# A change to a kernel

A Trainium2 kernel in raw Bass. Each change is traced through the code before it is run; then its result is given, and at the end why.

## The inputs

From the reference program:

~~~python
D_MODEL = 1024
BATCH = 1
SEQ = 512
DEPTH = 4
N_MIXERS = 3
HEAD_DIM = 64
N_HEADS = D_MODEL // HEAD_DIM
Q_BLOCK = 128
NSA_KV_GROUPS = 4
NSA_CMP_LEN = 32
NSA_CMP_STRIDE = 16
NSA_CMP_HIDDEN = 256
NSA_SEL_LEN = 64
NSA_TOP_N = 16
NSA_WINDOW = 512
NSA_IN_DIM = N_HEADS * HEAD_DIM + 6 * NSA_KV_GROUPS * HEAD_DIM + 3 * N_HEADS
SB_IN_DIM = 3 * N_HEADS * HEAD_DIM
SWA_KV_HEADS = 2
SWA_WINDOW = 128
SWA_IN_DIM = (N_HEADS + 2 * SWA_KV_HEADS) * HEAD_DIM
D_FF = 2816
CONV_WIDTH = 3
RMS_EPS = 1e-6
NEG_INF = -1e30
SEL_FORCE = 1e4
N_NSA_LAYERS = (DEPTH + 2) // 3
N_SB_LAYERS = (DEPTH + 1) // 3
N_SWA_LAYERS = DEPTH // 3
kernel_name = "hybrid_nsa_stickbreak_swasink_convffn"
_drawn_inputs = setup_inputs
def setup_inputs(seed: int = 0) -> dict:
    key = jax.random.key(seed)
    ks = jax.random.split(key, 20)
    f32 = jnp.float32
    hd = N_HEADS * HEAD_DIM
    def nrm(k, shape, fan_in):
        return jax.random.normal(k, shape, f32) * fan_in ** -0.5
    return {
        'x': jax.random.normal(ks[0], (BATCH, SEQ, D_MODEL), f32),
        'norm_g': 1.0 + 0.1 * jax.random.normal(ks[1], (DEPTH, 4, D_MODEL), f32),
        'nsa_w_in': nrm(ks[2], (N_NSA_LAYERS, D_MODEL, NSA_IN_DIM), D_MODEL),
        'nsa_cmp_pos': 0.1 * jax.random.normal(ks[3], (N_NSA_LAYERS, 2, NSA_CMP_LEN, HEAD_DIM), f32),
        'nsa_cmp_w1': nrm(ks[4], (N_NSA_LAYERS, 2, NSA_CMP_LEN * HEAD_DIM, NSA_CMP_HIDDEN), NSA_CMP_LEN * HEAD_DIM),
        'nsa_cmp_w2': nrm(ks[5], (N_NSA_LAYERS, 2, NSA_CMP_HIDDEN, HEAD_DIM), NSA_CMP_HIDDEN),
        'nsa_w_out': nrm(ks[6], (N_NSA_LAYERS, hd, D_MODEL), hd),
        'sb_w_in': nrm(ks[7], (N_SB_LAYERS, D_MODEL, SB_IN_DIM), D_MODEL),
        'sb_w_out': nrm(ks[8], (N_SB_LAYERS, hd, D_MODEL), hd),
        'swa_w_in': nrm(ks[9], (N_SWA_LAYERS, D_MODEL, SWA_IN_DIM), D_MODEL),
        'swa_sinks': 0.5 * jax.random.normal(ks[10], (N_SWA_LAYERS, N_HEADS), f32),
        'swa_w_out': nrm(ks[11], (N_SWA_LAYERS, hd, D_MODEL), hd),
        'ffn_w_up': nrm(ks[12], (DEPTH, D_MODEL, 2 * D_FF), D_MODEL),
        'ffn_conv_w': nrm(ks[13], (DEPTH, CONV_WIDTH, 2 * D_FF), CONV_WIDTH),
        'ffn_conv_b': 0.02 * jax.random.normal(ks[14], (DEPTH, 2 * D_FF), f32),
        'ffn_w_down': nrm(ks[15], (DEPTH, D_FF, D_MODEL), D_FF),
    }
def setup_inputs(seed=0):
    import zlib
    import numpy as np
    out = dict(_drawn_inputs(seed))
    spreads = {}
    factors = {}
    for name, (base, spread) in spreads.items():
        noise = np.random.default_rng([zlib.crc32(name.encode()), seed]).standard_normal(out[name].shape)
        drawn = base * np.exp(spread * noise) if base else spread * noise
        out[name] = jnp.asarray(drawn.astype(out[name].dtype))
    for name, factor in factors.items():
        out[name] = (out[name] * factor).astype(out[name].dtype)
    return out
~~~

## The kernel

This version passes the check below. Parts that the changes do not touch are left out, as marked.

~~~python
from contextlib import ExitStack
import numpy as np
import concourse.bass as bass
from concourse import mybir
F32 = mybir.dt.float32
F32R = mybir.dt.float32r
ALU = mybir.AluOpType
ACT = mybir.ActivationFunctionType
AX_X = mybir.AxisListType.X
P = 128
D = 1024
T = 512
DC = D // P
TC = T // P
TH = T // 2
DEPTH = 4
H = 16
DH = 64
G = 4
R = H // G
# ... lines 21 to 23 left out
CMP_LEN, CMP_STRIDE, CMP_HID = 32, 16, 256
N_CMP = (T - CMP_LEN) // CMP_STRIDE + 1
NB = 32
# ... lines 27 to 31 left out
AHEAD = 3
# ... lines 33 to 42 left out
MIX_UNITS = {"nsa": 28, "sb": 24, "swa": 10}
class Marks:
    def __init__(self, sem, start=0):
        self.sem, self.n, self.off, self.first = sem, start, None, start
    def then(self, ins):
        ins.then_inc(self.sem, 1)
        self.n += 1
        return self.n if self.off is None else self.off + self.n
    def enter(self, i, per):
        self.off, self.first, self.per = i * per, self.n, per
# ... lines 53 to 60 left out
        self.kinds = kinds
# ... lines 62 to 64 left out
        for kind in kinds:
# ... lines 66 to 80 left out
def hybrid_layers(nc, ins, out, kinds=KIND):
    plan = Plan(kinds)
    base0 = (nc.sbuf_base + 63) // 64 * 64
    with ExitStack() as ctx:
        def sem(name):
            return ctx.enter_context(nc.semaphore(name))
        K = 1024
        A_ = 96 * K
        T_ = 184 * K
        class Space:
            def __init__(self, start, end):
                self.at, self.end = start, end
            def __call__(self, name, shape, dt):
                size = int(np.prod(shape[1:])) * (2 if dt == mybir.dt.bfloat16 else 4)
                t = nc.alloc_sbuf_tensor_at(name, shape, dt, offset=base0 + self.at)
                self.at += (size + 31) // 32 * 32
                assert self.at <= self.end, (name, self.at, self.end)
                return t
# ... lines 99 to 139 left out
        evac_v = sem("evac_v")
        evac_s = sem("evac_s")
        ones_set = sem("ones_set")
        v_chain = sem("v_chain")
# ... lines 144 to 174 left out
        for kind in kinds:
# ... lines 176 to 178 left out
        def panel_free(pe, p, i=None, step=0):
            if p >= 2:
                pe.wait_ge(evac_v, at(i, step, v_after[p - 1]))
                if s_after[p - 1]:
                    pe.wait_ge(evac_s, s_after[p - 1])
        def bank(p, o):
            return psum[:, 4 * (p % 2) + o, :]
# ... lines 186 to 189 left out
        def load_units(sp, w, first, u0, count, done=0):
# ... lines 191 to 207 left out
        def split_lo(dve, u, i=None):
            if u >= plan.units:
                return
            dve.wait_ge(hi_done, at(i, 4, u + 1))
            nc.vector.tensor_tensor(w_lo[:, u % RING, :], w_raw[:, u % RING, :],
                                    w_hi[:, u % RING, :].bitcast(F32), ALU.subtract).then_inc(split_done, 1)
# ... lines 214 to 231 left out
        def unit_products(pe, p, u, xhi, xlo, first, last, i=None):
            pe.wait_ge(split_done, at(i, 4, u + 1))
            unit_matmuls(p, u, xhi, xlo, first, last, bank_done if last else None)
        def unit_matmuls(p, u, xhi, xlo, first, last, by_bank=None):
# ... lines 236 to 290 left out
        def x_panel(pe, p, u0, n, i=None, step=0, turn=4, ready=None, banks=None, before=None):
# ... lines 292 to 489 left out
        def act_ffn_panel(act, l, p, i, steps):
# ... lines 491 to 493 left out
            if 0 in steps:
                if i is None or p == 0:
                    act.wait_ge(conv_landed, 32 * (l + 1))
                for q in (0, 1, 2, 3):
# ... lines 498 to 500 left out
                    nc.scalar.activation(cv[:, o, :], xo[:, o, 2:T + 2], ACT.Identity, bias=conv_b[:, bass.ds(cc, 1)],
                                         scale=conv_w[:, 2, bass.ds(cc, 1)]).then_inc(tap_done, 1)
# ... lines 503 to 506 left out
            if 2 in steps:
                for a in range(2):
                    act.wait_ge(prod_done, n2 + (a + 1))
                    nc.scalar.activation(ah[:, bass.ds(col + a, 1), :], cv[:, 2 + a, :], ACT.Copy).then_inc(ah_done, 1)
        def dve_ffn_panel(dve, ch, l, p, i, steps):
# ... lines 512 to 515 left out
            if 0 in steps:
# ... lines 517 to 519 left out
                for q in range(4):
# ... lines 521 to 523 left out
                    nc.vector.tensor_tensor(xo[:, o, 2:T + 2], bank(pp, o), rb[:], ALU.mult).then_inc(xo_done, 1)
                dve.wait_ge(xo_done, n4 + 4)
                dve.sem_inc(evac_v, 1)
            for a in range(2):
                if 1 + a in steps:
# ... lines 529 to 534 left out
                    for o, m in zip((a, 2 + a), marks):
                        cc = col + (a + FC * (o // 2))
                        dve.wait_ge(v_chain, m)
                        nc.vector.scalar_tensor_tensor(
                            cv[:, o, :], xo[:, o, 0:T], conv_w[:, 0, bass.ds(cc, 1)], cv[:, o, :], ALU.mult, ALU.add).then_inc(conv_done, 1)
            if 3 in steps:
                for a in range(2):
                    dve.wait_ge(ah_done, n2 + (a + 1))
                    nc.vector.tensor_tensor(al[:, bass.ds(col + a, 1), :], cv[:, 2 + a, :],
                                            ah[:, bass.ds(col + a, 1), :].bitcast(F32), ALU.subtract).then_inc(a_ready, 1)
        def pool_ffn(pool, l):
            with pool.Fori(0, UP_PANELS) as i:
                for a in range(2):
                    pool.wait_ge(silu_done, i * 2 + (2 * UP_PANELS * l + a + 1))
                    pool.wait_ge(conv_done, i * 4 + (4 * UP_PANELS * l + 2 * a + 2))
                    nc.gpsimd.tensor_tensor(cv[:, 2 + a, :], cv[:, a, :], cv[:, 2 + a, :], ALU.mult).then_inc(prod_done, 1)
# ... lines 551 to 569 left out
        def split_hi8(act, u, i):
            act.wait_ge(raw_landed[u % RING], i * 32 + 16 * (u // RING + 1))
            act.wait_ge(units_done, i * 8 + (u - RING + 1))
            nc.scalar.activation(w_hi[:, u % RING, :], w_raw[:, u % RING, :], ACT.Copy).then_inc(hi_done, 1)
        def split_lo8(dve, u, i):
            dve.wait_ge(hi_done, i * 8 + (u + 1))
            nc.vector.tensor_tensor(w_lo[:, u % RING, :], w_raw[:, u % RING, :],
                                    w_hi[:, u % RING, :].bitcast(F32), ALU.subtract).then_inc(split_done, 1)
# ... lines 578 to 609 left out
        seen = tail(2816, "seen", [P, TC])
        soft = Space(t_start, t_start + 16 * K + 256)
        sp_ = soft("scores", [P, 4, T], F32)
        pt = soft("pt", [P, 2, T], F32)
        tb_at = soft.at
        stats = Space(tb_at, soft.end)("stats", [P, 4, TC, H], F32)
        ns = Space(A_, T_)
        kh = [ns(f"kh{b}", [P, G, T], F32R) for b in range(1)]
        kl = [ns(f"kl{b}", [P, G, T], F32R) for b in range(1)]
# ... lines 619 to 621 left out
        qt = ns("qt", [P, DC, T], F32)
        vt = [ns(f"v{b}", [P, TC, G, DH + 1], F32) for b in range(2)]
        o_at = ns.at
        ot = ns("o", [P, TC, D], F32)
        u2_at = ns.at
# ... lines 627 to 641 left out
        for c, start in ((0, t_start), (1, o_at)):
            xcf.append(Space(start, start + 8 * K)(f"xcf{c}", [P, 16, G, N_CMP], F32))
            xcl.append(Space(start, start + 8 * K)(f"xcl{c}", [P, 16, G, N_CMP], F32R))
            xch.append(Space(start + 8 * K, start + 16 * K)(f"xch{c}", [P, 16, G, N_CMP], F32R))
        ktmp = Space(u2_at, u2_at + 4 * K)("ktmp", [P, 2, T], F32)
        hs = Space(o_at, o_at + 8 * K)
# ... lines 648 to 655 stand in the diff
        sv_t = sbs("sv_t", [P, TC, D], F32)
        sb_t = Space(t_start, t_start + 16 * K + 256)
        keep = sb_t("keep", [P, 4, T], F32)
# ... lines 659 to 682 left out
        xcf_done = sem("xcf_done")
        xch_done = sem("xch_done")
        xc_ready = sem("xc_ready")
# ... lines 686 to 691 stand in the diff
        ckv_ready = sem("ckv_ready")
        cs_done = sem("cs_done")
        cb_done = sem("cb_done")
        ca_done = sem("ca_done")
        ce_done = sem("ce_done")
        cp_ready = sem("cp_ready")
        ct_done = sem("ct_done")
        cpt_ready = sem("cpt_ready")
        co_done = sem("co_done")
        co_ready = sem("co_ready")
        qh_done = sem("qh_done")
        qs_ready = sem("qs_ready")
        s_done = sem("s_done")
# ... lines 705 to 711 left out
        om_done = sem("om_done")
        oa_done = sem("oa_done")
        ott_done = sem("ott_done")
# ... lines 715 to 721 stand in the diff
        sb_before = [sum(x == "sb" for x in kinds[:l]) for l in range(len(kinds))]
        SB_TILES = 5 * H // 2
        nsa_before = [sum(x == "nsa" for x in kinds[:l]) for l in range(len(kinds))]
# ... lines 725 to 730 stand in the diff
        def sp_mixer(sp, l, kind):
            u0 = plan.mix_u[l]
            j = sum(x == kind for x in kinds[:l])
            first, w = MIX_UNITS[kind], ins[kind + "_in"]
            load_units(sp, w, first * j, u0, 4, 0 if l else AHEAD)
# ... lines 736 to 747 left out
            load_units(sp, w, first * j + 4, u0 + 4, first - 4)
            load_units(sp, ins[kind + "_out"], OUT_UNITS * j, plan.out_u[l], OUT_UNITS)
        def three(out, lh, ll, rh, rl, start, stop, **kw):
# ... lines 751 to 757 stand in the diff
                u = us[j]
                pe.wait_ge(split_done, u + 1)
                wh = w_hi[:, u % RING, :].rearrange("p (k c) -> p k c", k=2)
# ... lines 761 to 766 stand in the diff
                    for t in range(TC):
                        tok = slice(t * P, (t + 1) * P)
                        mm = three(bank(p, 2 + t // 2)[:, 256 * (t % 2):256 * (t % 2) + 256], xh[:, c, tok], xl[:, c, tok],
                                   wh[:, k, 256:512], wl[:, k, 256:512], c == 0 and t % 2 == 0, c == DC - 1,
                                   skip_group_check=True)
                mm.then_inc(units_done, 1)
        def act_k(act, l, b, c0, n_o, rep=1):
            for o in range(n_o):
                act.wait_ge(kt_done, kc_before[l] + c0 + o + 1)
                for a in range(2):
                    g = 2 * o + a
                    src = ktmp[64 * a:64 * a + 64, o, :].unsqueeze(1).to_broadcast([64, rep, T])
                    for e in (a, 1 - a):
# ... lines 780 to 786 stand in the diff
                    s_ = slice(64 * a, 64 * a + 64)
                    gs_ = slice(g * rep, (g + 1) * rep)
                    m = ch.then(nc.vector.tensor_tensor(kl[b][s_, gs_, :], ktmp[s_, o, :].unsqueeze(1).to_broadcast([64, rep, T]),
                                                        kh[b][s_, gs_, :].bitcast(F32), ALU.subtract))
                dve.wait_ge(v_chain, m)
                for a in range(2):
                    g = 2 * o + a
                    s_, d_ = slice(64 * a, 64 * a + 64), slice(64 * (1 - a), 64 * (1 - a) + 64)
                    gs_ = slice(g * rep, (g + 1) * rep)
                    x = nc.vector.tensor_copy(kl[b][d_, gs_, :], kl[b][s_, gs_, :].bitcast(F32))
                x.then_inc(k_ready, 1)
        def dve_q(dve, ch, l, half, p, u_end, scale, dst, banks=None):
            if banks is None:
                dve.wait_ge(units_done, u_end)
            for o in range(4):
                if banks is not None and o < 3:
                    dve.wait_ge(banks, 3 * sum(x == "swa" for x in kinds[:l]) + o + 1)
# ... lines 804 to 807 left out
            dve.wait_ge(v_chain, m)
            dve.sem_inc(evac_v, 1)
            dve.sem_inc(q_done, 1)
# ... lines 811 to 814 left out
        def dve_k(dve, ch, l, b, p, u_end, n_o):
            dve.wait_ge(units_done, u_end)
            for o in range(n_o):
                nc.vector.tensor_tensor(ktmp[:, o, :], bank(p, o), rb[:], ALU.mult).then_inc(kt_done, 1)
        def act_v(act, ch, b, p, u_end):
            act.wait_ge(units_done, u_end)
            for t in range(TC):
                m = ch.then(nc.scalar.activation(vt[b][:, t, :, 0:DH],
                                                 bank(p, 2 + t // 2)[:, 256 * (t % 2):256 * (t % 2) + 256].rearrange("p (g d) -> p g d", d=DH),
                                                 ACT.Copy, scale=rt[:, t:t + 1]))
            act.wait_ge(s_chain, m)
            act.sem_inc(evac_s, 1)
            act.sem_inc(v_ready, 1)
        def windows(kind):
            if kind == "nsa":
                return [(0, i + 1) for i in range(TC)]
            return [(max(i - 1, 0), min(i + 1, 2)) for i in range(TC)]
# ... lines 832 to 838 stand in the diff
            ahead()
            if late:
                late()
            for it in range(G - 1):
                turn(it, True)
            turn(G - 1, False)
        def pe_attention(pe, l, kind, panel=None):
            tl = tiles(kind)
            n = len(tl)
            s0, h0 = 4 * jobs_before[l], heads_before[l]
            def scores(it, s):
                w, s_ = s // n, s % n
                b, r, i, k0, nk = tl[s_]
                if i == TC - 1 and b == 0:
# ... lines 853 to 862 stand in the diff
                nc.tensor.matmul(out_, lhs, kh[b][:, kg, cols].rearrange("p o t -> p (o t)"), start=True, stop=False)
                nc.tensor.matmul(out_, lhs, kl[b][:, kg, cols].rearrange("p o t -> p (o t)"), start=False, stop=True).then_inc(s_done, 1)
            def turn(it, more):
                def transposes(s):
                    b, r, i, k0, nk = tl[s]
                    pe.wait_ge(exp_done, it * n + (s0 + s + 1))
                    if s >= 2:
                        pe.wait_ge(*copied(s0, it * n + s - 2))
# ... lines 871 to 873 left out
                def values(s):
                    b, r, i, k0, nk = tl[s]
                    pe.wait_ge(*copied(s0, it * n + s))
# ... lines 877 to 891 left out
            def ahead():
# ... lines 893 to 896 left out
        def dve_attention(dve, ch, l, kind, late=None):
            tl = tiles(kind)
            n, nb = len(tl), (2 if kind == "nsa" else 1)
            s0, h0, j0, oa0 = 4 * jobs_before[l], heads_before[l], jobs_before[l], oa_before[l]
            def queries(it, r):
# ... lines 902 to 909 stand in the diff
                job = s % n // 4
                dve.wait_ge(s_done, it * n + (s0 + s + 1))
                if s >= 4:
                    dve.wait_ge(t_done, it * n + (s0 + s - 3))
                away = dist[:, T - nk * P:T] if kind == "nsa" else dist[:, 2 * P - nk * P:2 * P]
                c = 4 * job + i
                x = nc.vector.tensor_tensor_reduce(out=sp_[:, s % 4, 0:nk * P], in0=psum[:, half_of(l, s % 4), 0:nk * P], in1=away,
                                                   scale=slope(R * (it + w) + r), scalar=lowest(it, w, r) if kind == "swa" else 3e38,
# ... lines 918 to 921 left out
            def turn(it, more):
                def output(job, steps):
# ... lines 924 to 926 left out
                    if 0 in steps:
                        dve.wait_ge(pv_done, it * n + (1 + s0 + 4 * job + 4))
# ... lines 929 to 934 left out
                    if 1 in steps:
                        dve.wait_ge(v_chain, mark[0])
                        mark[0] = ch.then(nc.vector.reciprocal(cs, rs))
                    if 2 in steps and kind == "nsa":
                        dve.wait_ge(v_chain, mark[0])
                        gate = gat[:, :, bass.ds(it * (R * 3) + (3 * r + 1 + b), 1)].rearrange("p t o -> p (t o)")
                        mark[0] = ch.then(nc.vector.tensor_tensor(cs, cs, gate, ALU.mult))
                    if 3 in steps:
                        dve.wait_ge(v_chain, mark[0])
                        bc = cs.unsqueeze(2).to_broadcast([P, TC, DH])
                        if kind == "nsa":
                            dve.wait_ge(oa_done, it * (n // 4) + (OM_FREE + oa0 + job - 1))
                            nc.vector.tensor_tensor(om[:, job % 2, :, :], bk[:, :, 0:DH], bc, ALU.mult).then_inc(om_done, 1)
                        else:
                            nc.vector.tensor_tensor(ot[:, :, bass.ds((it * R + r) * DH, DH)], bk[:, :, 0:DH], bc, ALU.mult).then_inc(om_done, 1)
                mark = [0]
                for s in range(n):
                    job = s // 4 - 1
                    if s % 4 >= 2:
                        nk = tl[s][4]
                        dve.wait_ge(t_done, it * n + (s0 + s + 1))
                        dve.wait_ge(pv_done, it * n + (s0 + s))
                        nc.vector.tensor_copy(pt[:, s % 2, 0:nk * P], psum[:, half_of(l, 4 + s % 2), 0:nk * P]).then_inc(ptv_done, 1)
# ... lines 958 to 961 left out
                    if more or s + 4 < n:
                        biased(it, s + 4)
                    if job >= 0 and s % 4 == 1:
# ... lines 965 to 980 stand in the diff
            tl = tiles(kind)
            n, nb = len(tl), (2 if kind == "nsa" else 1)
            s0, h0, j0 = 4 * jobs_before[l], heads_before[l], jobs_before[l]
            def queries(it, r):
                a = r % 2
# ... lines 986 to 994 stand in the diff
                    job = s // 4
                    c = 4 * job + i
                    act.wait_ge(sm_done, it * n + (s0 + s + 1))
                    nc.scalar.activation(sp_[:, s % 4, 0:nk * P], sp_[:, s % 4, 0:nk * P], ACT.Exp, scale=-1.0,
                                         bias=mins[:, c:c + 1]).then_inc(exp_done, 1)
                    if kind == "swa" and i == 0:
                        act.wait_ge(om_done, it * (n // 4) + (OM_FREE + j0 + job - 1))
                        nc.scalar.activation(esink[:, job % 2, :], mins[:, 4 * job:4 * job + 4], ACT.Exp, scale=1.0,
                                             bias=esink_bias(it, r)).then_inc(es_done, 1)
                def copy(s):
                    nk = tl[s][4]
                    act.wait_ge(t_done, it * n + (s0 + s + 1))
                    act.wait_ge(pv_done, it * n + (s0 + s))
                    nc.scalar.activation(pt[:, s % 2, 0:nk * P], psum[:, half_of(l, 4 + s % 2), 0:nk * P], ACT.Copy).then_inc(pts_done, 1)
                for s in range(n):
# ... lines 1010 to 1027 stand in the diff
            s0, h0, j0, oa0 = 4 * jobs_before[l], heads_before[l], jobs_before[l], oa_before[l]
            def turn(it, more):
                def add(job):
# ... lines 1031 to 1035 left out
                    nc.gpsimd.tensor_tensor(dst, dst, om[:, job % 2, :, :], ALU.add).then_inc(oa_done, 1)
# ... lines 1037 to 1047 left out
        def act_turn_o(act, l, p):
            for c in range(DC):
                act.wait_ge(ott_done, DC * turned_before[l] + c + 1)
                nc.scalar.activation(xh[:, c, :], bank(p + 1, c % 4), ACT.Copy).then_inc(oh_done, 1)
        def dve_turn_o(dve, l, p):
            for c in range(DC):
                dve.wait_ge(oh_done, 8 * l + c + 1)
                nc.vector.tensor_tensor(xl[:, c, :], bank(p + 1, c % 4), xh[:, c, :].bitcast(F32), ALU.subtract).then_inc(o_ready, 1)
# ... lines 1056 to 1076 left out
        def pe_nsa(pe, l):
            k, n, u0, p0 = nsa_before[l], 2 * l, plan.mix_u[l], plan.mix_p[l]
            A, B, S, C, W = p0 + 2, p0 + 3, p0 + 4, p0 + 5, p0 + 6
# ... lines 1080 to 1098 left out
            def queries(j):
                u = u0 + QB_UNITS[j]
                if j == 0:
                    panel_free(pe, B)
                pe.wait_ge(split_done, u + 1)
# ... lines 1104 to 1111 stand in the diff
                        mm = nc.tensor.matmul(bank(C, i)[:, 2 * NB * hp:2 * NB * (hp + 1)], qt[:, hp, i * P:(i + 1) * P],
                                              ck[:, 2 * hp // R, :, :].rearrange("p a n -> p (a n)"), start=True, stop=True,
                                              skip_group_check=True)
                mm.then_inc(cs_done, 1)
            def turned(i):
                pe.wait_ge(cp_ready, 2 * k + i // 2 + 1)
                if i < 2:
                    pe.wait_ge(ca_done, 2 * k + 2)
                else:
                    pe.wait_ge(cpt_ready, TC * k + i - 1)
                for g in range(G):
# ... lines 1123 to 1135 stand in the diff
                if j:
                    hidden(2 * j)
                    hidden(2 * j + 1)
                queries(j)
# ... lines 1140 to 1166 left out
            selected(3)
            cmp_scores(1)
            window(0)
# ... lines 1170 to 1192 stand in the diff
            split_his(act, u0 + 1, 3)
            act_rb(act, ch, n, p0 + 1, True)
            act.wait_ge(mix_landed, 16 * small_before[l])
            nc.scalar.activation(gwh[:], gw[:], ACT.Copy).then_inc(gw_hi, 1)
            split_his(act, u0 + 4, 2)
            for c in range(2):
                act.wait_ge(xcf_done, 2 * k + c + 1)
                nc.scalar.activation(xch[c][:], xcf[c][:], ACT.Copy).then_inc(xch_done, 1)
# ... lines 1201 to 1205 left out
            act.sem_inc(gates_done, 1)
# ... lines 1207 to 1211 left out
            act.sem_inc(evac_s, 1)
            act.sem_inc(hb_done, 1)
            nc.scalar.preload_act_table_set(LN_EXP)
            split_his(act, u0 + 19, 5)
            def exps(half):
                act.wait_ge(ca_done, 2 * k + half + 1)
                v = sp_[:, 2 * half:2 * half + 2, :]
                nc.scalar.activation(v, v, ACT.Exp, scale=-1.0).then_inc(ce_done, 1)
            def mixed(i):
                act.wait_ge(co_done, TC * k + i + 1)
                for q in range(2):
                    m = ch.then(nc.scalar.activation(ot[:, i, 512 * q:512 * q + 512], mix_bank(p0, i, q), ACT.Copy))
                act.wait_ge(s_chain, m)
                act.sem_inc(co_ready, 1)
            exps(0)
            act_v(act, ch, 0, p0 + 4, u0 + 24)
            split_hi(act, u0 + 24 + AHEAD)
            act_k(act, l, 0, 0, 2)
# ... lines 1230 to 1240 stand in the diff
            k, n, u0, p0 = nsa_before[l], 2 * l, plan.mix_u[l], plan.mix_p[l]
            split_los(dve, u0 + 1, 3)
            dve.wait_ge(gw_hi, k + 1)
            nc.vector.tensor_tensor(gwl[:], gw[:], gwh[:].bitcast(F32), ALU.subtract).then_inc(gw_ready, 1)
# ... lines 1245 to 1248 left out
            for c in range(2):
                for o in range(2):
                    for a in range(2):
                        s_ = slice(64 * a, 64 * a + 64)
# ... lines 1253 to 1256 left out
            dve.wait_ge(v_chain, m)
            dve.sem_inc(evac_v, 1)
            dve.wait_ge(mix_landed, 16 * small_before[l])
            for c in range(2):
                for g in range(G):
                    for half in range(2):
                        src = strided(u2, c, g, 8 * half)
                        pb = pos[:, c, 8 * half:8 * half + 8].unsqueeze(2).to_broadcast([P, 8, N_CMP])
                        m = ch.then(nc.vector.tensor_tensor(xcf[c][:, 8 * half:8 * half + 8, g, :], src, pb, ALU.add))
                dve.wait_ge(v_chain, m)
# ... lines 1267 to 1277 stand in the diff
            split_los(dve, u0 + 9, 11)
            dve_q(dve, ch, l, 1, p0 + 3, u0 + 20, -SCALE, qt)
            split_lo(dve, u0 + 20 + AHEAD)
# ... lines 1281 to 1289 left out
            dve.wait_ge(v_chain, m)
            dve.sem_inc(hidv_done, 1)
# ... lines 1292 to 1296 left out
            for a in range(2):
                s_ = slice(64 * a, 64 * a + 64)
                nc.vector.tensor_copy(ck[s_, :, a, 0:N_CMP], bank(p0 + 5, 0)[s_, 0:NX].rearrange("p (g n) -> p g n", g=G))
            for r in range(R):
                s_ = slice(NB * r, NB * r + NB)
                z = nc.vector.tensor_copy(cvb[s_, :, r * DH:(r + 1) * DH], bank(p0 + 5, 1)[s_, 0:G * DH].rearrange("p (g d) -> p g d", g=G))
            m = ch.then(z)
            dve.wait_ge(v_chain, m)
            dve.sem_inc(ckv_ready, 1)
            split_lo(dve, u0 + 23 + AHEAD)
            dve.wait_ge(cb_done, k + 1)
            dve.wait_ge(v_chain, gated)
# ... lines 1309 to 1314 left out
            def lowered(half):
# ... lines 1316 to 1319 left out
                dve.wait_ge(v_chain, m)
                dve.wait_ge(v_chain, ch.then(nc.vector.tensor_reduce(stat(0, half), v, AX_X, ALU.min)))
                nc.vector.tensor_tensor(v, v, spread(0, half), ALU.subtract).then_inc(ca_done, 1)
            def weighted(half):
                v = rows(half)
                dve.wait_ge(ce_done, 2 * k + half + 1)
                dve.wait_ge(v_chain, ch.then(nc.vector.tensor_reduce(stat(0, half), v, AX_X, ALU.add)))
                dve.wait_ge(v_chain, ch.then(nc.vector.tensor_scalar(stat(0, half), stat(0, half), 1e-30, None, ALU.max)))
                dve.wait_ge(v_chain, ch.then(nc.vector.reciprocal(stat(1, half), stat(0, half))))
                dve.wait_ge(v_chain, ch.then(nc.vector.tensor_tensor(stat(3, half), stat(1, half), stat(2, half), ALU.mult)))
# ... lines 1330 to 1358 stand in the diff
            v = t[:, c, g, m0:m0 + 8 * N_CMP]
            return v.rearrange("p (n m) -> p m n", m=8)
        def pool_nsa(pool, l):
            k = nsa_before[l]
# ... lines 1363 to 1366 left out
            nc.gpsimd.memset(hidv[:], 0.0).then_inc(hz_done, 1)
            for i in range(TC):
# ... lines 1369 to 1375 stand in the diff
            first_panel(pe, p0, u0, n)
            pe_rsum(pe, n, p0 + 1, True)
# ... lines 1378 to 1388 left out
                mm.then_inc(units_done, 1)
            def late_queries(first_scores):
# ... lines 1391 to 1397 stand in the diff
                panel_free(pe, p0 + 4)
            pe_attention(pe, l, "swa", late_queries)
            pe_out(pe, l, ot)
        def act_swa(act, ch, l):
# ... lines 1402 to 1406 left out
            for t in range(TC):
                for g in range(SG):
                    src = bank(p0 + 1, 1)[:, t * P + g * DH:t * P + (g + 1) * DH]
                    m = ch.then(nc.scalar.activation(vt[0][:, t, 2 * g:2 * g + 2, 0:DH],
                                                     src.unsqueeze(1).to_broadcast([P, 2, DH]), ACT.Copy, scale=rt[:, t:t + 1]))
            act.wait_ge(s_chain, m)
# ... lines 1413 to 1419 stand in the diff
            act_turn_o(act, l, plan.out_p[l])
            act_out(act, l)
        def dve_swa(dve, ch, l):
# ... lines 1423 to 1430 left out
            dve.wait_ge(kt_done, kc_before[l] + 1)
            dve.sem_inc(evac_v, 1)
# ... lines 1433 to 1435 left out
            dve.wait_ge(v_chain, ch.then(nc.vector.tensor_scalar(neg_sinks[:], sinks[:], -1.0, None, ALU.mult)))
# ... lines 1437 to 1446 left out
        def pe_sb(pe, l):
# ... lines 1448 to 1469 left out
            def scores(s):
                if s >= 4:
                    pe.wait_ge(share_done, n0 + s - 2)
                both = [sb_tile(s), sb_tile(s + 1)]
                for q in range(len(both[0])):
                    for a in range(2):
                        e, i, at_ = both[a][q]
                        s_ = slice(64 * a, 64 * a + 64)
                        mm = nc.tensor.matmul(psum[:, half_of(l, (s + a) % 4), at_:at_ + (i + 1) * P], sq_t[s_, e // 2, i * P:(i + 1) * P],
                                              sk_t[s_, e // 2, 0:(i + 1) * P], start=True, stop=True, skip_group_check=True)
                        if q == len(both[0]) - 1:
                            mm.then_inc(z_done, 1)
# ... lines 1482 to 1520 left out
        def act_sb(act, ch, l):
# ... lines 1522 to 1525 left out
            def values(half):
                act.wait_ge(units_done, u0 + 20 + 4 * half)
                for t in range(TC):
                    m = ch.then(nc.scalar.activation(sv_t[:, t, 512 * half:512 * half + 512], bank(p0 + 4 + half, t), ACT.Copy,
                                                     scale=rt[:, t:t + 1]))
                act.wait_ge(s_chain, m)
                act.sem_inc(evac_s, 1)
                act.sem_inc(v_ready, 1)
# ... lines 1534 to 1537 left out
            def sigmoids(s):
# ... lines 1539 to 1541 left out
                nc.scalar.activation(keep[:, s % 4, :], psum[:, half_of(l, s % 4), :], ACT.Sigmoid, scale=-1.0).then_inc(keep_done, 1)
# ... lines 1543 to 1545 left out
            def copy(s):
# ... lines 1547 to 1549 left out
                nc.scalar.activation(wt[:, s % 4, :], psum[:, half_of(l, 4 + s % 2), :], ACT.Copy).then_inc(wt_done, 1)
            def output(c):
                act.wait_ge(spv_done, n0 + 10 * (c // 2 + 1))
                nc.scalar.activation(xh[:, c, :], psum[:, half_of(l, 6 + c % 2), :], ACT.Copy).then_inc(oh_done, 1)
# ... lines 1554 to 1743 left out
def constants():
# ... lines 1745 to 1754 left out
    end = np.arange(N_CMP) * CMP_STRIDE + CMP_LEN - 1
# ... lines 1756 to 1761 left out
def kernel(**inputs):
# ... lines 1763 to 1768 left out
    ins = {k: nc.dram_tensor(k, v.shape, mybir.dt.from_np(v.dtype), kind="ExternalInput").ap() for k, v in arrays.items()}
# ... lines 1770 to 1774 left out
~~~

## The check

Each version is built for the chip and then run in the instruction-level simulator with its race detector on. The run must end, and the outputs must be finite and agree with the reference within bounds. A version can fail by a data race, a semaphore race, a deadlock, NaN or inf, wrong values, a read of memory that it has not written, or a refusal by the build. The simulator fills memory that was never written with NaN and refuses most reads of bytes that still belong to an earlier tile.

## Change 1, to the kernel above

~~~diff
--- before.py
+++ after.py
@@ -648,8 +648,9 @@
         hb = hs("hb", [NX, 2, CMP_HID], F32)
         hid = hs("hid", [P, 2, NX], F32)
         hidv = hs("hidv", [P, 2, G, R, NB], F32)
-        qs = Space(u2_at + 4 * K, u2_at + 8 * K)("qs", [P, 2, T], F32R)
-        om = Space(u2_at, u2_at + 4 * K)("om", [P, 2, TC, DH], F32)
+        late_pt = Space(o_at + 12 * K, o_at + 16 * K)("late_pt", [P, 2, T], F32)
+        qs = Space(u2_at + 4 * K, u2_at + 12 * K)("qs", [P, R, T], F32R)
+        om = Space(tb_at + K, soft.end)("om", [P, 2, TC, DH], F32)
         sbs = Space(A_, T_)
         sq_t = sbs("sq_t", [P, DC, T], F32)
         sk_t = sbs("sk_t", [P, DC, T], F32)
@@ -686,6 +687,9 @@
         kt_done = sem("kt_done")
         kh_done = sem("kh_done")
         k_ready = sem("k_ready")
+        wkh_done = sem("wkh_done")
+        wkx_done = sem("wkx_done")
+        wkl_done = sem("wkl_done")
         v_ready = sem("v_ready")
         hidv_done = sem("hidv_done")
         ckv_done = sem("ckv_done")
@@ -715,7 +719,7 @@
         oh_done = sem("oh_done")
         o_ready = sem("o_ready")
         def half_of(l, k):
-            return k if kinds[l] == "nsa" else k ^ 4
+            return k ^ 4
         JOBS = {"nsa": 2 * H, "swa": H, "sb": 0, None: 0}
         jobs_before = [sum(JOBS[x] for x in kinds[:l]) for l in range(len(kinds) + 1)]
         turned_before = [sum(x in ('nsa', 'swa') for x in kinds[:l]) for l in range(len(kinds))]
@@ -725,6 +729,7 @@
         heads_before = [H * sum(x in ("nsa", "swa") for x in kinds[:l]) for l in range(len(kinds))]
         kvs_before = [sum({"nsa": 2, "swa": 1}.get(x, 0) for x in kinds[:l]) for l in range(len(kinds))]
         kc_before = [sum({"nsa": 4, "swa": 1}.get(x, 0) for x in kinds[:l]) for l in range(len(kinds))]
+        kr_before = [sum({"nsa": 2, "swa": 1}.get(x, 0) for x in kinds[:l]) for l in range(len(kinds))]
         oa_before = [sum({"nsa": 2 * H}.get(x, 0) for x in kinds[:l]) for l in range(len(kinds))]
         smalls = {"nsa": 9, "sb": 1, "swa": 2}
         small_before = [sum(smalls.get(x, 0) for x in kinds[:l + 1]) for l in range(len(kinds))]
@@ -751,7 +756,7 @@
             nc.tensor.matmul(out, lh, rh, start=start, stop=False, **kw)
             nc.tensor.matmul(out, ll, rh, start=False, stop=False, **kw)
             return nc.tensor.matmul(out, lh, rl, start=False, stop=stop, **kw)
-        def kv_panel(pe, p, us, js=range(4)):
+        def kv_panel(pe, p, us, js=range(4), halfway=None):
             if 0 in js:
                 panel_free(pe, p)
             for j in js:
@@ -761,6 +766,8 @@
                 wl = w_lo[:, u % RING, :].rearrange("p (k c) -> p k c", k=2)
                 for k in range(2):
                     c = 2 * j + k
+                    if k and halfway:
+                        halfway()
                     for o in range(2):
                         three(bank(p, o), wh[:, k, o * P:(o + 1) * P], wl[:, k, o * P:(o + 1) * P],
                               xh[:, c, :], xl[:, c, :], c == 0, c == DC - 1)
@@ -780,7 +787,7 @@
                         nc.scalar.activation(kh[b][64 * e:64 * e + 64, g * rep:(g + 1) * rep, :], src, ACT.Copy).then_inc(kh_done, 1)
         def dve_k_low(dve, ch, l, b, c0, n_o, rep=1):
             for o in range(n_o):
-                dve.wait_ge(kh_done, 4 * (kc_before[l] + c0 + o + 1))
+                dve.wait_ge(kh_done, 4 * (kr_before[l] + c0 + o + 1))
                 m = None
                 for a in range(2):
                     g = 2 * o + a
@@ -832,7 +839,7 @@
         def tiles(kind):
             nb = 2 if kind == "nsa" else 1
             win = windows(kind)
-            return [(b, r, i, win[i][0], win[i][1]) for r in range(R) for b in range(nb) for i in reversed(range(TC))]
+            return [(b, r, i, win[i][0], win[i][1]) for b in range(nb) for r in range(R) for i in reversed(range(TC))]
         def copied(s0, s):
             return (pts_done if s % 4 < 2 else ptv_done), s0 // 2 + 2 * (s // 4) + s % 2 + 1
         def heads_loop(engine, ahead, turn, late=None):
@@ -853,10 +860,11 @@
                     pe.wait_ge(qs_ready, it * R + (h0 + R * w + r + 1))
                 if s >= 4:
                     pe.wait_ge(sm_done, it * n + (s0 + s - 3))
-                if kind == "nsa" and it == 0 and s == 4:
-                    pe.wait_ge(k_ready, kc_before[l] + 4)
+                if b and r == 0 and i == TC - 1:
+                    pe.wait_ge(wkl_done, G * nsa_before[l] + it + w + 1)
+                    pe.wait_ge(wkx_done, G * nsa_before[l] + it + w + 1)
                     pe.wait_ge(v_ready, kvs_before[l] + 2)
-                lhs = qs[:, r % 2, i * P:(i + 1) * P]
+                lhs = qs[:, r, i * P:(i + 1) * P]
                 cols = slice(k0 * P, (k0 + nk) * P)
                 out_ = psum[:, half_of(l, s % 4), 0:nk * P]
                 kg = bass.ds(it + w, 1) if w or not isinstance(it, int) else slice(it, it + 1)
@@ -902,8 +910,8 @@
                 a = r % 2
                 s_, d_ = slice(64 * a, 64 * a + 64), slice(64 * (1 - a), 64 * (1 - a) + 64)
                 dve.wait_ge(qh_done, it * R + (h0 + r + 1))
-                nc.vector.scalar_tensor_tensor(qs[d_, r % 2, :], qt[s_, 2 * it + r // 2, :], 1.0 / slope(R * it + r),
-                                               qs[s_, r % 2, :].bitcast(F32), ALU.mult, ALU.subtract).then_inc(qs_ready, 1)
+                nc.vector.scalar_tensor_tensor(qs[d_, r, :], qt[s_, 2 * it + r // 2, :], 1.0 / slope(R * it + r),
+                                               qs[s_, r, :].bitcast(F32), ALU.mult, ALU.subtract).then_inc(qs_ready, 1)
             def biased(it, s):
                 w = s // n
                 b, r, i, k0, nk = tl[s % n]
@@ -965,16 +973,37 @@
                         output(job, (0,))
                     if job >= 0 and s % 4 == 2:
                         output(job, (2,))
-                    r = s // (4 * nb) + 2
-                    if s % (4 * nb) == (5 if nb == 2 else 1) and (more or r < R):
-                        queries(it, r)
+                    if kind == "nsa":
+                        if it == 0 and s in WIN_LOW:
+                            win_low(WIN_LOW.index(s))
+                        if more and s >= 16 and s % 4 == 3:
+                            queries(it + 1, s // 4 - R)
+                    else:
+                        r = s // 4 + 2
+                        if s % 4 == 1 and (more or r < R):
+                            queries(it + r // R, r % R)
                 output(n // 4 - 1, (0, 1, 2, 3))
+            def win_low(x):
+                g, a = x // 2, x // 2 % 2
+                s_, d_ = slice(64 * a, 64 * a + 64), slice(64 * (1 - a), 64 * (1 - a) + 64)
+                if x % 2 == 0:
+                    dve.wait_ge(wkh_done, G * nsa_before[l] + g + 1)
+                    low_mark[0] = ch.then(nc.vector.tensor_tensor(kl[1][s_, g, :], ktmp[s_, g // 2, :], kh[1][s_, g, :].bitcast(F32), ALU.subtract))
+                else:
+                    dve.wait_ge(v_chain, low_mark[0])
+                    nc.vector.tensor_copy(kl[1][d_, g, :], kl[1][s_, g, :].bitcast(F32)).then_inc(wkl_done, 1)
+            low_mark = [0]
             def ahead():
                 queries(0, 0)
                 queries(0, 1)
+                if late and kind == "nsa":
+                    late()
                 for s in range(4):
                     biased(0, s)
-            heads_loop(dve, ahead, turn, late)
+                if kind == "nsa":
+                    queries(0, 2)
+                    queries(0, 3)
+            heads_loop(dve, ahead, turn, late if kind == "swa" else None)
             if kind == "nsa":
                 dve.wait_ge(oa_done, OM_FREE + oa0 + 2 * H)
         def act_attention(act, l, kind, late=None):
@@ -986,9 +1015,9 @@
                 s_ = slice(64 * a, 64 * a + 64)
                 if kind == "swa" and R * it + r == H // 2:
                     act.wait_ge(q_done, qn_before[l] + 2)
-                if r >= 2:
-                    act.wait_ge(s_done, it * n + (s0 + 4 * nb * (r - 1)))
-                nc.scalar.activation(qs[s_, r % 2, :], qt[s_, 2 * it + r // 2, :], ACT.Copy, scale=1.0 / slope(R * it + r)).then_inc(qh_done, 1)
+                if it:
+                    act.wait_ge(s_done, it * n + (s0 - n + 4 * R * (nb - 1) + 4 * (r + 1)))
+                nc.scalar.activation(qs[s_, r, :], qt[s_, 2 * it + r // 2, :], ACT.Copy, scale=1.0 / slope(R * it + r)).then_inc(qh_done, 1)
             def turn(it, more):
                 def exps(s):
                     b, r, i, k0, nk = tl[s]
@@ -1010,18 +1039,34 @@
                     exps(s)
                     if 1 <= s % 4 <= 2:
                         copy(s - 1)
-                    r = s // (4 * nb) + 2
-                    if s % (4 * nb) == (4 if nb == 2 else 0) and (more or r < R):
-                        queries(it, r)
+                    if kind == "nsa":
+                        if it == 0 and s in WIN_TWIN:
+                            win_twin(WIN_TWIN.index(s))
+                        if more and s >= 16 and s % 4 == 2:
+                            queries(it + 1, s // 4 - R)
+                    else:
+                        r = s // 4 + 2
+                        if s % 4 == 0 and (more or r < R):
+                            queries(it + r // R, r % R)
+            def win_twin(g):
+                a = g % 2
+                act.wait_ge(kt_done, kc_before[l] + 2 + g // 2 + 1)
+                nc.scalar.activation(kh[1][64 * (1 - a):64 * (1 - a) + 64, g, :], ktmp[64 * a:64 * a + 64, g // 2, :], ACT.Copy).then_inc(wkx_done, 1)
             def ahead():
                 queries(0, 0)
                 queries(0, 1)
-            heads_loop(act, ahead, turn, late)
+                if late and kind == "nsa":
+                    late()
+                    queries(0, 2)
+                    queries(0, 3)
+            heads_loop(act, ahead, turn, late if kind == "swa" else None)
             act.wait_ge(om_done, OM_FREE + jobs_before[l + 1])
         def slope(head):
             return float(np.float32(2.0 ** (-8.0 * (head + 1) / H)))
         def esink_bias(it, r):
             return sinks[:, bass.ds(it * R + r, 1)]
+        WIN_TWIN = (1, 6, 12, 17)
+        WIN_LOW = (2, 4, 8, 10, 14, 16, 20, 22)
         def pool_attention(pool, l, kind):
             tl = tiles(kind)
             n, nb = len(tl), (2 if kind == "nsa" else 1)
@@ -1104,8 +1149,8 @@
                 unit_matmuls(B, u, lambda q: xh[:, 2 * j + q, :], lambda q: xl[:, 2 * j + q, :], j == 0, j == 3)
             def selected(*js):
                 kv_panel(pe, S, [u0 + 20 + x for x in range(4)], js)
-            def window(*js):
-                kv_panel(pe, W, [u0 + 24 + x for x in range(4)], js)
+            def window(j, halfway=None):
+                kv_panel(pe, W, [u0 + 24 + x for x in range(4)], (j,), halfway)
             def cmp_scores(half):
                 for i in (2 * half, 2 * half + 1):
                     for hp in range(H // 2):
@@ -1123,13 +1168,20 @@
                     mm = nc.tensor.transpose(bank(C, 2 + i % 2)[:, g * P:(g + 1) * P], sp_[:, i, g * P:(g + 1) * P], ident[:])
                 mm.then_inc(ct_done, 1)
             def mixed(i):
-                pe.wait_ge(cpt_ready, TC * k + (i + 1, i + 1, TC, TC)[i])
-                if i in (1, 3):
-                    pe.wait_ge(co_ready, TC * k + (i + 1) // 2)
+                pe.wait_ge(cpt_ready, TC * k + (1, TC, TC, TC)[i])
+                if i >= 2:
+                    pe.wait_ge(co_ready, TC * k + i - 1)
                 for g in range(G):
-                    mm = nc.tensor.matmul(mix_bank(p0, i, g // 2)[:, 256 * (g % 2):256 * (g % 2) + 256], pt[:, i % 2, g * P:(g + 1) * P],
+                    shares = (pt[:, i, :] if i < 2 else late_pt[:, i - 2, :])[:, g * P:(g + 1) * P]
+                    mm = nc.tensor.matmul(mix_bank(p0, i, g // 2)[:, 256 * (g % 2):256 * (g % 2) + 256], shares,
                                           cvb[:, g, :], start=True, stop=True, skip_group_check=True)
                 mm.then_inc(co_done, 1)
+            def turn_late():
+                turned(2)
+                turned(3)
+            def mix_late():
+                mixed(2)
+                mixed(3)
             hidden(0)
             hidden(1)
             for j in range(4):
@@ -1170,23 +1222,21 @@
             window(1)
             turned(0)
             turned(1)
-            window(2)
+            window(2, turn_late)
             mixed(0)
-            turned(2)
-            turned(3)
-            window(3)
             mixed(1)
-            mixed(2)
-            mixed(3)
+            window(3, mix_late)
             pe.wait_ge(co_ready, TC * (k + 1))
-            panel_free(pe, W + 2)
-            pe.wait_ge(k_ready, kc_before[l] + 2)
+            pe.wait_ge(k_ready, kr_before[l] + 2)
             pe.wait_ge(v_ready, kvs_before[l] + 1)
-            pe_attention(pe, l, "nsa")
+            def first(scores):
+                scores()
+                panel_free(pe, W + 2)
+            pe_attention(pe, l, "nsa", first)
             pe.wait_ge(oa_done, OM_FREE + oa_before[l] + 2 * H)
             pe_out(pe, l, ot)
         def mix_bank(p0, i, half):
-            return bank(p0 + 5, 2 * (i == 2) + half)
+            return bank(p0 + 5, 2 * (i % 2) + half)
         qn_before = [sum({"nsa": 2, "sb": 4, "swa": 2}.get(x, 0) for x in kinds[:l]) for l in range(len(kinds))]
         def act_nsa(act, ch, l):
             k, n, u0, p0 = nsa_before[l], 2 * l, plan.mix_u[l], plan.mix_p[l]
@@ -1230,11 +1280,12 @@
             exps(1)
             split_his(act, u0 + 25, 3)
             mixed(0)
-            act_v(act, ch, 1, p0 + 6, u0 + 28)
             mixed(1)
-            mixed(2)
-            mixed(3)
-            act_attention(act, l, "nsa", lambda: act_k(act, l, 1, 2, 2))
+            def between():
+                mixed(2)
+                mixed(3)
+                act_v(act, ch, 1, p0 + 6, u0 + 28)
+            act_attention(act, l, "nsa", between)
             act_turn_o(act, l, plan.out_p[l])
             act_out(act, l)
         def dve_nsa(dve, ch, l):
@@ -1267,11 +1318,13 @@
                 dve.sem_inc(xcf_done, 1)
                 if c == 0:
                     split_lo(dve, u0 + 5 + AHEAD)
-            for c in range(2):
+            def low_flat(c):
                 dve.wait_ge(xch_done, 2 * k + c + 1)
                 nc.vector.tensor_tensor(xcl[c][:], xcf[c][:], xch[c][:].bitcast(F32), ALU.subtract).then_inc(xc_ready, 1)
                 split_lo(dve, u0 + 6 + c + AHEAD)
+            low_flat(0)
             dve_q(dve, ch, l, 0, p0 + 1, u0 + 8, -SCALE, qt)
+            low_flat(1)
             split_lo(dve, u0 + 8 + AHEAD)
             dve.wait_ge(gate_sum, k + 1)
             nc.vector.tensor_tensor(glog[:], bank(p0 + 2, 3)[0:48, :], rb[0:48, :], ALU.mult).then_inc(glog_done, 1)
@@ -1330,29 +1383,28 @@
                 nc.vector.tensor_tensor(v, v, spread(3, half), ALU.mult).then_inc(cp_ready, 1)
             def turned(i):
                 dve.wait_ge(ct_done, TC * k + i + 1)
-                if i >= 2:
-                    dve.wait_ge(co_done, TC * k + i - 1)
-                nc.vector.tensor_copy(pt[:, i % 2, :], bank(p0 + 5, 2 + i % 2)).then_inc(cpt_ready, 1)
+                nc.vector.tensor_copy(pt[:, i, :] if i < 2 else late_pt[:, i - 2, :], bank(p0 + 5, 2 + i % 2)).then_inc(cpt_ready, 1)
             lowered(0)
             dve_k(dve, ch, l, 0, p0 + 4, u0 + 24, 2)
             dve.wait_ge(kt_done, kc_before[l] + 2)
             dve.sem_inc(evac_v, 1)
             split_lo(dve, u0 + 24 + AHEAD)
             lowered(1)
-            dve_k_low(dve, ch, l, 0, 0, 2)
             weighted(0)
             split_lo(dve, u0 + 25 + AHEAD)
             weighted(1)
-            split_lo(dve, u0 + 26 + AHEAD)
             turned(0)
             turned(1)
+            split_lo(dve, u0 + 26 + AHEAD)
+            turned(2)
+            turned(3)
+            dve_k_low(dve, ch, l, 0, 0, 2)
             split_lo(dve, u0 + 27 + AHEAD)
-            turned(2)
-            dve_k(dve, ch, l, 1, p0 + 6, u0 + 28, 2)
-            dve.wait_ge(kt_done, kc_before[l] + 4)
-            dve.sem_inc(evac_v, 1)
-            turned(3)
-            dve_attention(dve, ch, l, "nsa", lambda: dve_k_low(dve, ch, l, 1, 2, 2))
+            def window_keys():
+                dve_k(dve, ch, l, 1, p0 + 6, u0 + 28, 2)
+                dve.wait_ge(kt_done, kc_before[l] + 4)
+                dve.sem_inc(evac_v, 1)
+            dve_attention(dve, ch, l, "nsa", window_keys)
             dve_turn_o(dve, l, plan.out_p[l])
             dve_out(dve, l)
         def strided(t, c, g, m0):
@@ -1369,7 +1421,10 @@
                 x = nc.gpsimd.tensor_tensor(sp_[:, i, :].rearrange("p (h n) -> p h n", n=NB), dcm[:, i, :].unsqueeze(1).to_broadcast([P, H, NB]),
                                             slopes[:].unsqueeze(2).to_broadcast([P, H, NB]), ALU.mult)
             x.then_inc(cb_done, 1)
-            pool.wait_ge(cp_ready, 2 * (k + 1))
+            for g in range(G):
+                pool.wait_ge(kt_done, kc_before[l] + 2 + g // 2 + 1)
+                s_ = slice(64 * (g % 2), 64 * (g % 2) + 64)
+                nc.gpsimd.tensor_copy(kh[1][s_, g, :], ktmp[s_, g // 2, :]).then_inc(wkh_done, 1)
             pool_attention(pool, l, "nsa")
         def pe_swa(pe, l):
             n, u0, p0 = 2 * l, plan.mix_u[l], plan.mix_p[l]
@@ -1391,7 +1446,7 @@
                 def begin(j):
                     if j == 3:
                         panel_free(pe, p0 + 3)
-                        pe.wait_ge(k_ready, kc_before[l] + 1)
+                        pe.wait_ge(k_ready, kr_before[l] + 1)
                         pe.wait_ge(v_ready, kvs_before[l] + 1)
                         first_scores()
                 x_panel(pe, p0 + 2, u0 + 6, n, banks=qb_done, before=begin)
@@ -1413,7 +1468,7 @@
             act.sem_inc(evac_s, 1)
             act.sem_inc(v_ready, 1)
             split_his(act, u0 + 7, 2)
-            act.wait_ge(k_ready, kc_before[l] + 1)
+            act.wait_ge(k_ready, kr_before[l] + 1)
             act.wait_ge(q_done, qn_before[l] + 1)
             act.wait_ge(mix_landed, 16 * small_before[l])
             act_attention(act, l, "swa", lambda: split_hi(act, u0 + 9 + AHEAD))
~~~

### Trace

1. Hunks in order.
- 648: adds `late_pt` (o_at+12K..16K); `qs` gets R slots (u2_at+4K..12K); `om` moves to tb_at+1K.
- 686: adds `wkh_done`, `wkx_done`, `wkl_done`.
- 715: `half_of` is `k ^ 4` for nsa too.
- 725, 780, 1391, 1413: `kr_before` counts `kh_done`, `k_ready`.
- 751, 761, 1104: `halfway` hook in `kv_panel`.
- 832: `b` becomes the outer tile index.
- 853: PE waits on `wkl_done`, `wkx_done`; reads `qs[:, r]`.
- 902, 965: DVE query slots and times, `win_low`.
- 986, 1010: ACT queries, `win_twin`.
- 1123, 1170: `mixed` waits, `mix_bank` by `i % 2`, scores before `panel_free`.
- 1230: ACT `between`.
- 1267: `low_flat(1)` after `dve_q`.
- 1330: DVE order, `window_keys`.
- 1369: GpSimd copies into `kh[1]`; its `cp_ready` wait goes.

2. Space. `late_pt` is 2·512·4 = 4096 B of 4096. `qs` is 8192 of 8192. `tb_at` = t_start+8K+4K; `stats` takes 1024 B; `om` takes 2·4·64·4 = 2048 B, 13K..15K, below 16K+256. All three asserts hold. What lies in u2_at+8K..12K is allocated in lines 627 to 641, left out.

3. Does `late_pt` collide with `ot[:, 3, :]`, the same bytes? DVE `turned(2)`, `turned(3)` write it under its own name after `ct_done`; these transposes follow the `hidden` matmuls that read `xch[1]` there, and the Trainium skill, "PSUM — Partial Sum Buffer", states that matmuls start and complete in program order. PE `mixed(2)`, `mixed(3)` read it after `cpt_ready >= 4k+4`. ACT `mixed(3)` overwrites it after `act.wait_ge(co_done, TC * k + i + 1)` = 4k+4, when both readers have finished.

4. Banks of panel C, k=0. `turned(2)` writes bank 2 after `cpt_ready >= 1`, `turned(3)` bank 3 after 2. `mixed(0)` writes banks 0, 1; `turned(0)` waited `ca_done >= 2`, so the scores there are consumed. `mixed(1)` writes 2, 3 after `cpt_ready >= 4`. `mixed(2)` reuses 0, 1 after `co_ready >= 1`, `mixed(3)` 2, 3 after `co_ready >= 2`. Each overwrite follows its reader. The hooks write C while W accumulates in the other four banks, so no written-bit of W is cleared.

5. A cycle through the hooks? `window(2)` needs `cpt_ready >= 2`; DVE gives it before `split_lo(u0+29)`. `mixed(1)` needs DVE `turned(3)`, behind `split_lo(u0+29)`, whose high half needs `units_done` of an earlier unit; `RING` and `split_his` are left out, and with RING 4 that unit is `window(1)`. `window(3)` needs ACT `mixed(0)`, `mixed(1)`, which precede `act_attention`. PE's `co_ready >= 4` comes from `between`, ahead of `act_v`. `panel_free(pe, W + 2)` needs `window_keys` and `act_v`, both issued before their engine waits on any attention score. The printed waits form no loop.

6. `half_of`: scores use banks 4..7, transposes 0, 1, values 2, 3. The first scores precede `panel_free`, so 4..7 must be C = p0+5, needing p0 even. `plan.mix_p` is left out. For even p0, `pe.wait_ge(co_ready, TC * (k + 1))` and the `cpt_ready` wait cover every reader of C, and transposes enter W's banks only after `panel_free`.

7. Counts. `act_k` now runs once per nsa layer: 2·2·2 = 8 `kh_done`, and `dve_k_low` gives 2 `k_ready`; swa gives 4 and 1. `kr_before` = 0, 2, 2, 3: swa waits `kh_done >= 12`, `k_ready >= 3`; layer 3 waits 16, 20 and `k_ready >= 5`. `kt_done` still rises by 4 per nsa layer, matching `kc_before`.

8. nsa queries, n=32. Tile s has b = s//16, r = s//4 % 4. Slot r is last read by tile 19+4r. ACT `queries(it+1, r)` at s = 18, 22, 26, 30 waits `s_done >= it*32 + s0 + 16 + 4(r+1)` = 20, 24, 28, 32 for it=0: exactly that tile. DVE follows at s = 19, 23, 27, 31 behind `qh_done`. The next group's tile 0 is biased at s=28 and its slot is ready at 19; r=3 is needed at tile 12. For it=3, `more` is false. In group 0, slots 2, 3 come in `ahead` after `biased(0..3)`, which need only `qs_ready >= h0+1`. Four increments per group agree with PE's wait.

9. swa queries, n=16: s = 0, 4, 8, 12 give (it,2), (it,3), (it+1,0), (it+1,1). (1,0) waits `s_done >= s0+4`; (1,2) waits s0+12; (3,3) waits s0+48. Each is the last reader of that slot in the previous group, and the `H // 2` test still fires at (2,0).

10. Window keys. `window_keys` rewrites `ktmp` after `dve_k_low`, which waited `kh_done` and `v_chain`, so the old readers have finished. For g=0, GpSimd writes `kh[1][0:64]` and ACT `kh[1][64:128]`, both after `kt_done >= kc+3`; g=1 swaps halves; g=2, 3 wait kc+4. DVE subtracts at s = 2, 8, 14, 20 after `wkh_done`, with both inputs on `s_`, and copies at 4, 10, 16, 22 after `v_chain`. PE first reads group 0 at tile 16, waiting `wkl_done >= 1`, `wkx_done >= 1`, given at s=4 and s=1; group 3 waits 4, or 8 in layer 3. All four quarters are written before the read. `om` has left `ktmp`'s bytes, so the late reads find keys.

11. Can `wkh_done` be met by the wrong copy, g=0 and g=1 using different cores? The Trainium skill, "GPSIMD Engine Reference", has an instruction complete only when all eight cores signal, idle ones included, and each core takes the copies in queue order. Its warning about reading what another core just wrote does not apply: DVE wrote the source, and `kt_done` guards it. Both operands are SBUF. On a float32r output from GpSimd the Trainium skill does not say.

12. Removed waits. `cp_ready >= 2(k+1)` on GpSimd: PE `turned(2)` waits for it, DVE waits `ct_done`, then raises `kt_done`, which GpSimd now waits on. `co_done` in DVE `turned`: `pt` is no longer rewritten in that phase. `k_ready >= kc+4`: replaced in step 10.

13. `om` overlaps `xch[0]`, read by `hidden` long before `pv_done`. Two adds into one head are now four jobs apart; the later `om` write waits `oa_done` two jobs back, which covers the earlier add. The mapping from job to (r, b) in `output` and `add` is left out. `low_flat(1)` keeps the split order u0+8, 9, 10, 11; PE's `xc_ready` waits are left out.

14. No printed line yields a fault. The riskiest new access is the early score write into banks 4..7, closed by `pe.wait_ge(co_ready, TC * (k + 1))` for even p0; next comes `ot[:, 3, :]` over `late_pt`, closed by the `co_done` wait. Open risks, ranked: a build refusal of the GpSimd float32r copy, a live tensor under `qs` slots 2, 3, and the job mapping. The version is expected to pass.

Verdict before the run: it passes the check (chance of passing: 64 in 100).

### Result

The version failed with a data race.

~~~text
RaceCondition: Serialization hazard (Pool instruction with Q7 core 0 reading SBUF partitions 64-79 then Pool instruction with Q7 core 4 reading SBUF partitions 64-79): the earlier instruction is Pool instruction #23 and engine Pool is only synchronized with Pool instructions through #20 when the current instruction issues; two Q7 cores both reading, or both writing, the same 16 SBUF partitions at the same time can corrupt data and hang the Pool engine (seen on trn2 hardware). Make the Pool engine wait for the earlier instruction's completion before it issues the current one.
Earlier instruction:
I-22872 :  PL TensorCopy wait:S[kt_done]>=4 out=[dt.float32r@kh1_88_set+132608:[[2048, 64], [1, 512]]] in=[dt.float32@ktmp_112_set+66048:[[1024, 64], [1, 512]]]  update:S[wkh_done]++1
Current instruction:
I-22874 :  PL TensorTensor wait:S[om_done]>=3 out=[dt.float32@o_93_set:[[4096, 128], [1024, 4], [1, 64]]] in=[dt.float32@o_93_set:[[4096, 128], [1024, 4], [1, 64]], dt.float32@om_118_set:[[512, 128], [1, 256]]] op=AluOpType.add  update:S[oa_done]++1
~~~

## Trying a fix

The earlier instruction is the window-key copy with g = 3: its offsets 132608 = 64·2048 + 3·512 and 66048 = 64·1024 + 512 start at partition 64, so Q7 core 0 serves 64-79. The current one is the first add in `pool_attention`, over 128 partitions, where core 4 serves 64-79. The add waits `om_done` >= 3. DVE's first `om_done` in this layer likely follows only one wait on `wkh_done`, the >= 1 of `win_low(0)`, so it proves the g = 0 copy finished (likely #20) and not #21 to #23. Change 1 set this off with the `nc.gpsimd.tensor_copy` line; step 11 considered only cores reading fresh data. The g = 1 copy has the same slip. Pool must see all four copies complete before any add. One wait on the copies' own semaphore, placed after the loop, supplies that for both.

~~~diff
--- before.py
+++ after.py
@@ -1426,4 +1426,5 @@
                 s_ = slice(64 * (g % 2), 64 * (g % 2) + 64)
                 nc.gpsimd.tensor_copy(kh[1][s_, g, :], ktmp[s_, g // 2, :]).then_inc(wkh_done, 1)
+            pool.wait_ge(wkh_done, G * (k + 1))
             pool_attention(pool, l, "nsa")
         def pe_swa(pe, l):
~~~

Each nsa layer adds G = 4 to `wkh_done`, so the wait asks 4 and then 8 and covers the copies with g = 1 and g = 3. They need only `kt_done`, which DVE raises in `window_keys` before its first turn, so no loop of waits arises. The full-width products before the copies are ordered through `cb_done` and DVE's `kt_done`. No space changes. The remaining risk is a second fault, above all the left-out job mapping. Chance of passing: 82 in 100.

The patched version passed the check.

The pass confirms that holding the adds until `wkh_done` reaches 4, then 8, ends the hazard; the patched version was not run on a chip. It cures the fault, since Pool now waits for real completions. The first add can no longer overlap the copies; the rest of the change stays. The message prints #20; with the g = 3 copy as #23 and the four copies issued back to back, #20 is the g = 0 copy. That only `win_low(0)`'s wait on `wkh_done` comes before the first `om_done` rests on left-out lines. No other printed place needs mending.

## Why change 1 failed

The rule comes from the checker's message: two Q7 cores must not both read, or both write, the same 16 partitions at one time, even in different tensors. Harm on a chip rests on its words "seen on trn2 hardware". Before the change, the printed Pool instructions ahead of the adds all started at partition 0, so each partition kept its core.

The trace in hindsight. Step 11 went wrong: "Its warning about reading what another core just wrote does not apply: DVE wrote the source, and `kt_done` guards it." It checked the copies' producer, and took a read of fresh data for the only hazard between cores. It never looked at what follows the copies on Pool, although step 10 has DVE wait for the g=3 copy only at s=20. Its opening question, "g=0 and g=1 using different cores", also missed that cores are counted from the operand's start partition: cores 0 to 3 serve both copies.

Step 14's "No printed line yields a fault" and the verdict fall with step 11, for the copy loop and the `pool_attention` call are both printed. None of its three ranked risks (float32r copy, `qs` slots, job mapping) was the fault, and the patched version passed with all three unchanged.

To carry over. Find each pair of GpSimd compute instructions whose operands start at different partitions and overlap in partitions, where both read or both write, even in different tensors. If different Q7 cores serve the same 16 partitions, GpSimd must have waited, itself or through another engine, for the earlier one's completion, or have executed an explicit drain, before it issues the later one.
